# A change to a kernel

A Trainium2 kernel in Tile. Each change is traced through the code before it is run; then its result is given, and at the end why.

## The inputs

From the reference program:

~~~python
D_MODEL = 1024
BATCH = 1
SEQ = 512
DEPTH = 2
DEC_BATCH = 8
DEC_SEQ = 8
PAST_LEN = 2048
PAGE_SIZE = 128
N_META = 16
D_FF = 2816
SSD_HEADS = 8
SSD_HEAD_DIM = 64
SSD_INNER = SSD_HEADS * SSD_HEAD_DIM
SSD_GROUPS = 2
SSD_STATE = 64
SSD_CONV = 4
SSD_CONV_DIM = SSD_INNER + 2 * SSD_GROUPS * SSD_STATE
CHUNK = 128
SB_HEADS = 8
SB_HEAD_DIM = 64
SB_WIDTH = SB_HEADS * SB_HEAD_DIM
BLOCK_Q = 128
D_MIX = SSD_INNER + SB_WIDTH
IN_COLS = SSD_INNER + SSD_CONV_DIM + SSD_HEADS + 3 * SB_WIDTH
EPS = 1e-6
kernel_name = 'hymba_ssd_stickbreaking_macaron_step'
~~~

The reference program's inputs, by name, type and shape:

~~~text
x_prompt: float32 [1, 512, 1024]
x_sample: float32 [8, 8, 1024]
cache_k: float32 [2, 160, 128, 8, 64]
cache_v: float32 [2, 160, 128, 8, 64]
state_ssm: float32 [2, 8, 8, 64, 64]
state_conv: float32 [2, 8, 3, 768]
page_table: int32 [8, 16]
meta_tokens: float32 [16, 1024]
norm_ffn1: float32 [2, 1024]
ffn1_w_gu: float32 [2, 1024, 5632]
ffn1_w_down: float32 [2, 2816, 1024]
norm_mix: float32 [2, 1024]
w_in: float32 [2, 1024, 2824]
conv_w: float32 [2, 4, 768]
conv_b: float32 [2, 768]
dt_bias: float32 [2, 8]
A_log: float32 [2, 8]
D_skip: float32 [2, 8]
ssd_norm: float32 [2, 512]
q_norm: float32 [2, 64]
k_norm: float32 [2, 64]
sb_bias: float32 [2, 8]
sb_out_norm: float32 [2, 512]
w_out: float32 [2, 1024, 1024]
norm_ffn2: float32 [2, 1024]
ffn2_w_gu: float32 [2, 1024, 5632]
ffn2_w_down: float32 [2, 2816, 1024]
~~~

## The kernel

This version passes the check below. Parts that the changes do not touch are left out, as marked.

~~~python
from contextlib import ExitStack
import numpy as np
import concourse.bass as bass
import concourse.tile as tile
from concourse import mybir
F32 = mybir.dt.float32
F32R = mybir.dt.float32r
BF16 = mybir.dt.bfloat16
I32 = mybir.dt.int32
AF = mybir.ActivationFunctionType
ALU = mybir.AluOpType
PSUM = bass.MemoryType.PSUM
# ... lines 13 to 16 left out
NTOK = 592
NPHYS = 160
BIG = -30000.0
CHUNKS = [(0, 16), (16, 128), (144, 128), (272, 128), (400, 128), (528, 64)]
def const_arrays():
    p = np.arange(128)
    f = np.float32
# ... lines 24 to 30 stand in the diff
        for m in range(4):
            for h in range(8):
                hb[32 * q + h, m] = (p // 64 + 2 * m == h)
    c["hb"] = hb
    bs = np.zeros((128, 128))
# ... lines 36 to 38 left out
    t8 = np.zeros((128, 64))
    o8 = np.zeros((128, 64))
    q64 = np.arange(64)
    same = q64[:, None] // 8 == q64[None, :] // 8
    t8[:64] = same & (q64[:, None] <= q64[None, :])
    o8[:64] = same
    c["tri8"] = t8
# ... lines 46 to 52 stand in the diff
    dsel = np.zeros((128, 8))
    for h in range(8):
        dsel[h, h] = 1.0
# ... lines 56 to 64 left out
    same = q64[:, None] // 8 == q64[None, :] // 8
# ... lines 66 to 85 left out
class Kern:
    def __init__(self, tc, ctx, I, O, CA, CM):
        self.tc, self.nc, self.I, self.O = tc, tc.nc, I, O
        self.CA, self.CM = CA, CM
        pool = lambda name, bufs, **kw: ctx.enter_context(tc.tile_pool(name=name, bufs=bufs, **kw))
        self.cp = pool("cp", 1)
        self.ap = pool("ap", 14)
        self.xp = pool("xp", 1)
# ... lines 94 to 100 stand in the diff
        self.pq = pool("pq", 1, space=PSUM)
        self.pm = pool("pm", 2, space=PSUM)
        self.dr = pool("dr", 1, space=DRAM)
    def cst(self, shape, name, dt=F32):
        return self.cp.tile(shape, dt, name=name)
    def act(self, name, shape=None, dt=F32):
        return self.ap.tile(shape or [128, NTOK], dt, name=name, tag="a")
    def tmp(self, name, shape=None, dt=F32):
        return self.tp.tile(shape or [128, 620], dt, name=name, tag="t")
    XTAGS = ["dec", "dec", "hx", "hx", "e2", "xd", "xe", "yt"]
# ... lines 111 to 117 stand in the diff
        return self.xp.tile(shape, F32, name=name, tag=tag, bufs=self.XTAGS.count(tag))
    def xtiles(self):
        self.X = [self.xp.tile([128, NTOK], F32, name=f"x{k}", tag=t, bufs=self.XTAGS.count(t))
# ... lines 121 to 128 stand in the diff
        return self.pg.tile(shape or [128, 512], F32, name=name, tag="g")
    def pair(self, name):
        return [self.bank(f"{name}{h}") for h in range(2)]
    def own(self, tag, shape):
        return self.pq.tile(shape, F32, name=tag, tag=tag)
    def mis(self, shape, name="mis"):
        return self.pm.tile(shape, F32, name=name, tag="pm")
    def cols(self, c0, n):
        self.c0, self.n = c0, n
        self.c1 = c0 + 2 * n
    def hv(self, t):
        return t[:, self.c0:self.c1].rearrange("p (a n) -> p a n", a=2)
# ... lines 141 to 143 left out
    def times_r(self, ps, t, P=128):
# ... lines 145 to 147 left out
    def setup(self):
        nc, I = self.nc, self.I
# ... lines 150 to 155 left out
        self.ident = self.c_ident
# ... lines 157 to 167 left out
        self.eps = self.cst([128, 1], "eps")
        nc.vector.memset(self.eps, 1e-6)
        self.XH, self.XL = [None] * KD, [None] * KD
# ... lines 171 to 176 left out
        for nm, per in rows:
# ... lines 178 to 182 left out
        for nm in ("q_norm", "k_norm"):
# ... lines 184 to 201 left out
        self.hp = self.cst([128, 48], "hp")
        for i, nm in enumerate(("dt_bias", "A_log", "sb_bias")):
# ... lines 204 to 208 left out
        self.nb = self.cst([128, 16], "nb")
# ... lines 210 to 225 left out
        pt = I["page_table"]
        for g in range(16):
            nc.sync.dma_start(ptk[8 * g:8 * g + 8, :], pt[:, g].partition_broadcast(8))
        ptr = pt.rearrange("b (a x) -> x (b a)", x=4)
        for x in range(4):
            nc.sync.dma_start(ptv[32 * x:32 * x + 32, :], ptr[x].partition_broadcast(32))
        kf = self.cst([128, 8], "kf")
        vf = self.cst([128, 32], "vf")
        nc.vector.tensor_copy(kf, ptk)
        nc.vector.tensor_copy(vf, ptv)
# ... lines 236 to 255 stand in the diff
        self.Cbd = [self.cst([128, 2, 128], f"cbd{i}") for i in range(1)]
        for t in self.Cbd:
            nc.gpsimd.memset(t, 0.0)
        self.car = [self.cst([2, 4, 4, 8], f"car{i}") for i in range(2)]
        for t in self.car:
            nc.gpsimd.memset(t, 1.0)
        self.zero = self.cst([128, 1], "zero")
# ... lines 263 to 267 left out
    def load_x(self):
        nc, I = self.nc, self.I
        self.xtiles()
        src = [(I["meta_tokens"], 16, 0)]
        xp = I["x_prompt"][0]
# ... lines 273 to 311 left out
        self.XH[k], self.XL[k] = self.half("mh"), self.half("ml")
# ... lines 313 to 319 left out
        self.XH[k], self.XL[k] = self.half("xh"), self.half("xl")
# ... lines 321 to 330 left out
    def rsqrt(self, out, v):
# ... lines 332 to 336 left out
        nc.vector.scalar_tensor_tensor(out, v, 1.5, out, ALU.add, ALU.mult)
    def norm_end(self):
        nc = self.nc
        a, b = self.c0, self.c1
        ps = self.pair("nps")
# ... lines 342 to 348 stand in the diff
        self.rsqrt(R[:, a:b], rv[:, a:b])
        self.R = R
    def raw(self, src, r0, nk, c0, ncol):
        t = self.wp.tile([128, 4, 256], F32, name="raw", tag="raw")
        self.nc.sync.dma_start(t[:, 0:nk, 0:ncol],
                               src[r0:r0 + nk * 128, c0:c0 + ncol].rearrange("(k p) c -> p k c", p=128))
# ... lines 355 to 357 left out
        hi = self.wp.tile([128, 4, 128], F32R, name="whi", tag="whi")
# ... lines 359 to 371 left out
    def gemm(self, src, r0, nk, c0, XH, XL, done, wide=2):
        kcs = []
        k = 0
        while k < nk:
            n = min(4, nk - k)
            kcs.append((k, n))
            k += n
        raws = {}
        def part(k, n, m, ps):
            if k not in raws:
                raws[k] = self.raw(src, r0 + k * 128, n, c0, wide * 128)
            hi, lo = self.split(raws[k], n, m)
            self.mm3(ps, hi, lo, n, XH[k:], XL[k:], k == 0, k + n == nk)
        for m in range(wide):
            ps = self.pair("g")
            for k, n in kcs:
                part(k, n, m, ps)
            done(m, ps)
    def ffn(self, wgu, wdn, after):
        nc = self.nc
        a, b = self.c0, self.c1
        R = self.R
        XH, XL = list(self.XH), list(self.XL)
# ... lines 395 to 422 left out
    def mixer(self, l):
        nc, I, O = self.nc, self.I, self.O
        win = I["w_in"][l]
        R = self.R
        XH, XL = list(self.XH), list(self.XL)
        spill = self.dr.tile([KD, 128, NTOK], F32, name=f"spill{l}")
        for k in range(KD):
            nc.sync.dma_start(spill[k], self.X[k])
        self.l = l
        q = self.headed(win, 1288, "q_norm", "q")
        self.past_prepare(q)
# ... lines 434 to 448 stand in the diff
        if l == 1:
            self.cols(16, 288)
        self.mix_ssd()
        self.mix_sb(OT)
# ... lines 453 to 457 left out
        for half in range(2):
            for mp in range(4):
                def odone(mi, ps):
                    m = 2 * mp + mi
                    x = self.X[m]
                    for p, v in self.each(ps, x):
                        nc.vector.tensor_tensor(v, p, v, ALU.add)
                    if half:
                        self.norm_tile(m, "norm_ffn2", l)
                self.gemm(wo, half * 512, 4, mp * 256, MH[4 * half:], ML[4 * half:], odone)
        self.norm_end()
# ... lines 469 to 491 stand in the diff
            ps = self.pair("hb")
            for h in range(2):
                nc.tensor.matmul(ps[h][:, 0:self.n], self.c_hb[32 * h:32 * h + 32, m * 128:(m + 1) * 128],
                                 r[32 * h:32 * h + 32, 0:self.n], start=True, stop=True)
            for p, v2 in self.each(ps, T[m]):
                nc.vector.scalar_tensor_tensor(v2, v2, g, p, ALU.mult, ALU.mult)
# ... lines 498 to 504 stand in the diff
    def kv_dst(self, nm, b):
        if b < 5:
            n = 128 if b < 4 else 16
            return self.O[nm + "_prompt"][self.l, 0, b * 128:b * 128 + n].rearrange("t h d -> t (h d)"), b * 128, n
        return self.O[nm + "_sample"][self.l].rearrange("b t h d -> (b t) (h d)"), 528, 64
# ... lines 510 to 515 left out
    def values(self, win):
        nc, R = self.nc, self.R
        vt = []
        def done(m, ps):
# ... lines 520 to 524 left out
        self.V = []
# ... lines 526 to 531 left out
    def conv(self, win):
        nc, R, l, I, O = self.nc, self.R, self.l, self.I, self.O
        cs = self.small("cs", [128, 6, 24], bufs=1)
        sc = I["state_conv"][l].rearrange("b t c -> (b t) c")
        ps = self.mis([128, 6, 24], "csp")
        for h in range(2):
            t = self.tmp("cst", [24, 384])
            nc.sync.dma_start(t, sc[:, h * 384:(h + 1) * 384])
            for j in range(3):
                nc.tensor.transpose(ps[:, 3 * h + j, :], t[:, j * 128:(j + 1) * 128], self.ident[0:24, 0:24])
        nc.vector.tensor_copy(cs, ps)
        co = self.small("co", [128, 6, 27], bufs=1)
        self.XC = []
# ... lines 545 to 559 stand in the diff
            for t in range(1, 4):
                nc.vector.scalar_tensor_tensor(acc[:, 0:616], u[:, t:t + 616], w[t], acc[:, 0:616], ALU.mult, ALU.add)
            nc.scalar.activation(u[:, 0:616], acc[:, 0:616], AF.Sigmoid)
            xc = self.act("xc")
            nc.vector.tensor_tensor(xc[:, 0:528], acc[:, 0:528], u[:, 0:528], ALU.mult)
            av = acc[:, 531:619].rearrange("p (s c) -> p s c", c=11)[:, :, 0:8]
            uv = u[:, 531:619].rearrange("p (s c) -> p s c", c=11)[:, :, 0:8]
            nc.vector.tensor_tensor(xc[:, 528:592].rearrange("p (s c) -> p s c", c=8), av, uv, ALU.mult)
# ... lines 568 to 579 stand in the diff
        nc, R, l = self.nc, self.R, self.l
        rw = self.small("dtr", [128, 8, 8], bufs=1)
        nc.sync.dma_start(rw, win[:, 1280:1288].rearrange("(k p) c -> p k c", p=128))
# ... lines 583 to 589 stand in the diff
            wt.append(t)
        ps = self.pair("dtp")
        for k in range(KD):
            for i, x in enumerate((self.XH[k], self.XL[k])):
                for h in range(2):
                    nc.tensor.matmul(ps[h][:, 0:self.n], wt[k // 4][:, k % 4, :], self.hv(x)[:, h, :],
# ... lines 596 to 598 left out
        pt = self.mis([128, 6, 8], "dtt")
        nc.vector.memset(pt, 0.0)
        for c, (t0, L) in enumerate(CHUNKS):
            nc.tensor.matmul(pt[0:L, c, :], df[0:64, t0:t0 + L], self.c_dsel[0:64, :], start=True, stop=True)
        sm = lambda n: self.small(n, [128, 6, 8], bufs=1)
        x, e, t, t2, p, self.dt, self.dA = (sm(n) for n in ("dx", "de", "dtn", "dt2", "dp", "dtv", "dA"))
# ... lines 605 to 607 left out
        nc.scalar.activation(e, e, AF.Exp, scale=-1.0)
# ... lines 609 to 618 left out
        nc.vector.tensor_tensor(self.dA, self.dt, bc(self.nA[:, l * 8:l * 8 + 8]), ALU.mult)
    def scan(self):
        nc, l, I, O = self.nc, self.l, self.I, self.O
        hT = self.small("hT", [128, 256], bufs=1)
        for c, (t0, L) in enumerate(CHUNKS):
            self.chunk(c, t0, L, hT)
            if c == 4:
# ... lines 626 to 632 stand in the diff
                    for b in range(2):
                        nc.sync.dma_start(dst[a, :, b], ho[64 * a:64 * a + 64, b, :].rearrange("p (g n) -> p g n", g=2))
    def chunk(self, c, t0, L, hT):
        nc, l, I, O = self.nc, self.l, self.I, self.O
        XC = self.XC
        smp = c == 5
        tri = self.c_tri8[0:64, :] if smp else self.c_tri[0:L, 0:L]
# ... lines 640 to 651 stand in the diff
        nc.vector.tensor_tensor(te[0:L], pc[0:L, 8:16], csn[0:L], ALU.add)
        nc.scalar.activation(te[0:L], te[0:L], AF.Exp)
# ... lines 654 to 666 stand in the diff
        dec = []
        for g in range(2):
            pd = self.mis([128, 4, L], "pd")
            nc.tensor.matmul(pd[0:L], self.m_id[0:L, 0:L], msk.unsqueeze(1).to_broadcast([L, 4, L]), start=True, stop=False)
            for h in range(4):
                nc.tensor.matmul(pd[0:L, h, :], dA[:, 4 * g + h:4 * g + h + 1].to_broadcast([L, L]), tri,
                                 start=False, stop=(h == 3))
            d = self.ssd("dec", [128, 4, L])
            for h in range(4):
                nc.scalar.activation(d[0:L, h, :], pd[0:L, h, :], AF.Exp, bias=csn[0:L, 4 * g + h:4 * g + h + 1])
# ... lines 677 to 683 stand in the diff
            nc.vector.tensor_tensor(dec[g][0:L], dec[g][0:L], pS[0:L, g, :].unsqueeze(1).to_broadcast([L, 4, L]), ALU.mult)
        px = self.mis([128, 8, 64], "px")
        for j in range(4):
            nc.tensor.transpose(px[0:L, 2 * j:2 * j + 2, :].rearrange("p a d -> p (a d)"), XC[j][:, t0:t0 + L], self.ident)
        xd = self.ssd("xd", [128, 8, 64])
# ... lines 689 to 702 stand in the diff
                self.sample_state(pO, cb, E2, bt, xe)
            else:
                for b in range(2):
                    nc.tensor.matmul(pO[:, b, :, 0:L], hT[:, b * 128:(b + 1) * 128], cb[:, :, 0:L], start=True, stop=True)
            yt = self.ssd("yt", [128, 4, 128])
# ... lines 708 to 713 stand in the diff
        if not smp:
            pt2 = self.mis([128, 256], "pst")
            for g in range(2):
                nc.tensor.matmul(pt2[64 * g:64 * g + 64, :], bt[0:L, 64 * g:64 * g + 64],
                                 xe[0:L, 4 * g:4 * g + 4, :].rearrange("p h d -> p (h d)"), start=True, stop=True)
            if c == 0:
                nc.vector.tensor_copy(hT, pt2)
            else:
                for g in range(2):
                    hg = hT[64 * g:64 * g + 64, :].rearrange("p (h d) -> p h d", h=4)
# ... lines 724 to 728 left out
    def sample_state(self, pO, cb, E2, bt, xe):
        nc, l, I, O = self.nc, self.l, self.I, self.O
        bm = []
        for g in range(2):
            t = self.ssd("bm", [64, 8, 64], "dec")
            nc.vector.tensor_tensor(t, bt[0:64, 64 * g:64 * g + 64].unsqueeze(1).to_broadcast([64, 8, 64]),
                                    self.c_seqm[0:64, :].unsqueeze(2).to_broadcast([64, 8, 64]), ALU.mult)
            bm.append(t)
        Ev = E2.rearrange("p (g b) t -> p b g t", g=2)
        for s2 in range(4):
            H0 = self.ssd("h0", [128, 2, 2, 2, 64], "hx")
            for s in range(2):
# ... lines 741 to 759 stand in the diff
                dst = O["ssm_sample"][l, 2 * s2 + s].rearrange("(g b a) p n -> (a p) g b n", g=2, b=2)
                for g in range(2):
                    nc.sync.dma_start(dst[:, g], H0[:, s, :, g, :])
    def normed(self, tiles, groups, gains, inv, k0):
        nc = self.nc
        a, b, n = self.c0, self.c1, self.n
        ss = self.mis([128, 296], "gs")
        for g, grp in enumerate(groups):
            for i, m in enumerate(grp):
                s = self.tmp("gsq")
# ... lines 770 to 776 stand in the diff
        v = self.tmp("gv", [128, 296])
        nc.scalar.activation(v[0:P, 0:n], ss[0:P, 0:n], AF.Identity, scale=inv, bias=self.eps[0:P])
        self.rsqrt(r[0:P, 0:n], v[0:P, 0:n])
        for g, grp in enumerate(groups):
            ps = self.pair("gb")
            for h in range(2):
                r0 = 64 * g + 32 * h
                nc.tensor.matmul(ps[h][:, 0:n], self.c_bsel[r0:r0 + 32, :], r[r0:r0 + 32, 0:n], start=True, stop=True)
            for m in grp:
                t = tiles[m]
# ... lines 787 to 806 stand in the diff
        self.normed(OT, [(0, 1, 2, 3)], lambda m: self.pcl("sb_out_norm", self.l, m), 1.0 / 512, 4)
    def sigmoids(self, be, st, z, bias, nbias):
        nc = self.nc
        nc.scalar.activation(be, z, AF.Sigmoid, scale=0.125, bias=bias)
        nc.scalar.activation(st, z, AF.Sigmoid, scale=-0.125, bias=nbias)
    def stay(self, st, rows, a, b):
        sv = st[0:rows, a + 1:b][:, ::-1]
        self.nc.vector.tensor_tensor_scan(sv, sv, self.zero[0:rows].to_broadcast([rows, b - a - 1]), 1.0, ALU.mult, ALU.add)
# ... lines 815 to 855 stand in the diff
        for hp in range(2):
            r0 = 64 * hp
            z = self.pair("z4")
            for m in range(4):
                for sgm in range(2):
                    nc.tensor.matmul(z[sgm][32 * m:32 * m + 32, 0:264], q[m][r0:r0 + 64, 496:528],
                                     k[m][r0:r0 + 64, 264 * sgm:264 * sgm + 264], start=True, stop=(sgm == 0),
# ... lines 863 to 869 stand in the diff
            self.stay(st, 128, 0, 528)
            nc.vector.tensor_tensor(be[:, 0:527], be[:, 0:527], st[:, 1:528], ALU.mult)
# ... lines 872 to 878 stand in the diff
            po = z[1][:, 256:320].rearrange("p (m q) -> p m q", m=4)
            for m in range(4):
                h = 2 * m + hp
                for kb in range(5):
                    if kb < 4:
                        lh, rh = V[kb][:, h * 64:(h + 1) * 64], wt[:, kb * 128 + 32 * m + 16:kb * 128 + 32 * m + 32]
# ... lines 885 to 888 left out
    def new_keys(self, q, k):
# ... lines 890 to 893 left out
        for hp in range(2):
            z = self.bank("zn", [64, 4, 64])
            r0 = 64 * hp
# ... lines 897 to 903 left out
        be = self.ssd("ben", [64, 8, 64], "xd")
        st = self.ssd("stn", [64, 8, 64], "xe")
        nc.scalar.activation(be, zs, AF.Sigmoid, scale=0.125)
        nc.scalar.activation(st, zs, AF.Sigmoid, scale=-0.125)
        for h in range(8):
            sv = st[:, h, 1:64][:, ::-1]
            nc.vector.tensor_tensor_scan(sv, sv, self.zero[0:64].to_broadcast([64, 63]), 1.0, ALU.mult, ALU.add)
        nc.vector.tensor_tensor(be[:, :, 0:63], be[:, :, 0:63], st[:, :, 1:64], ALU.mult)
        tot = self.small("totn", [64, 8], bufs=1)
        nc.vector.tensor_tensor(tot, st[:, :, 0], st[:, :, 1], ALU.mult)
        tb = self.ssd("tb", [64, 8, 64], "yt")
        nc.vector.tensor_copy(tb, tot.unsqueeze(2).to_broadcast([64, 8, 64]))
        pt = self.bank("ptn", [128, 4, 64])
# ... lines 917 to 935 stand in the diff
        for blk in range(4):
            ps = self.bank("rep", [128, 4, 64])
            for m in range(4):
# ... lines 939 to 941 left out
        self.oP = self.cp.tile([128, 4, 64], F32, name="oP", tag="oP")
    def past(self):
        for s in range(8):
            self.past_seq(s)
    def past_seq(self, s):
# ... lines 947 to 953 stand in the diff
        for half in range(2):
            sc = self.own("sc", [128, 2, 256])
# ... lines 956 to 962 stand in the diff
                    kns.append(kn.rearrange("p (t c) -> p t c", t=2))
                for quad in range(2):
                    kt = self.kv.tile([128, 4, 8, 32], F32, name="kt", tag="kt")
                    for u in range(2):
                        nc.vector.transpose(kt[:, 2 * u:2 * u + 2].rearrange("p t h i -> p t (h i)"),
                                            kns[u][:, :, 256 * quad:256 * quad + 256])
# ... lines 969 to 981 left out
        wts = []
        for quad in range(2):
# ... lines 984 to 986 left out
            pw = self.own("pw", [128, 4, 128])
            for cc in range(4):
                nc.tensor.transpose(pw[:, cc, :], be[quad][:, cc:512:4], self.ident)
            wt = self.kv.tile([128, 4, 16, 8], F32, name="wt", tag="wt")
# ... lines 991 to 999 left out
        nc.vector.tensor_tensor(car[:, 0], tv[:, 1], car[:, 1], ALU.mult)
        p2 = pw[:, 1, 0:2]
        nc.tensor.transpose(p2, car.rearrange("s a h q -> s (a h q)"), self.ident[0:2, 0:2])
# ... lines 1003 to 1025 stand in the diff
            for i in range(2):
                nc.tensor.matmul(pf[:, 2 * quad + i, :], obs[quad][:, i * 128:(i + 1) * 128], self.c_sel8, start=True, stop=True)
        nc.vector.tensor_copy(self.oP[:, :, 8 * s:8 * s + 8], pf)
    def run(self):
        I = self.I
# ... lines 1031 to 1054 left out
def build(nc, inputs):
    arrays, I, O = {}, {}, {}
# ... lines 1057 to 1059 left out
    for name, a in given.items():
        arrays["in_" + name] = a
        I[name] = nc.dram_tensor("in_" + name, a.shape, mybir.dt.from_np(a.dtype), kind="ExternalInput").ap()
    for name, shape in _OUTS:
        O[name] = nc.dram_tensor("out_" + name, shape, F32, kind="ExternalOutput").ap()
# ... lines 1065 to 1075 left out
~~~

## The check

Each version is built for the chip and then run in the instruction-level simulator with its race detector on. The run must end, and the outputs must be finite and agree with the reference within bounds. A version can fail by a data race, a semaphore race, a deadlock, NaN or inf, wrong values, a read of memory that it has not written, or a refusal by the build. The simulator fills memory that was never written with NaN and refuses most reads of bytes that still belong to an earlier tile. Tile gives a tile its slot at its first write; tiles of one tag take their slots in the order in which the code first writes them, while other ready work may be reordered; a deadlock over slots is found when the kernel is built.

## Change 1, to the kernel above

~~~diff
--- before.py
+++ after.py
@@ -24,7 +24,7 @@
     a32 = np.arange(32)
     c = {}
     c["ident"] = np.eye(128)
-    c["ones"] = np.ones((128, 128))
+    c["ones"] = np.ones((128, 1))
     c["qsel"] = np.stack([(p[:, None] // 64 + 2 * m == np.arange(32)[None, :]) for m in range(4)], 1)
     hb = np.zeros((128, 4, 128))
     for q in range(4):
@@ -46,7 +46,7 @@
     c["one8"] = o8
     c["srep"] = p[:, None] % 32 == p[None, :] % 32
     c["sel8"] = (p[:, None] % 8 == np.arange(8)[None, :])
-    c["mko"] = ((p[:, None] // 8) % 4 == np.arange(256)[None, :] // 64)
+    c["mko"] = ((p[:, None] // 8) % 4 == np.arange(4)[None, :])
     sm = np.zeros((128, 8))
     sm[:64] = q64[:, None] // 8 == np.arange(8)[None, :]
     c["seqm"] = sm
@@ -94,7 +94,6 @@
         self.hp_ = pool("xh", 16)
         self.wp = pool("wp", 3)
         self.tp = pool("tp", 6)
-        self.pp = pool("pp", 2)
         self.kv = pool("kv", 2)
         self.sm = pool("sm", 2)
         self.pg = pool("pg", 3, space=PSUM)
@@ -111,7 +110,7 @@
     def hidden(self, name):
         self.nh = (getattr(self, "nh", 0) + 1) % 16
         if self.nh < 2:
-            return self.kv.tile([128, NTOK], F32R, name=name, tag="kn")
+            return self.kv.tile([128, NTOK], F32R, name=name, tag="kn", bufs=6)
         return self.ap.tile([128, NTOK], F32R, name=name, tag="a")
     def ssd(self, name, shape, tag=None):
         tag = tag or name
@@ -121,8 +120,6 @@
                   for k, t in enumerate(self.XTAGS)]
     def half(self, name, dt=F32R, shape=None):
         return self.hp_.tile(shape or [128, NTOK], dt, name=name, tag="xh")
-    def att(self, name, shape=None):
-        return self.pp.tile(shape or [128, 528], F32, name=name, tag="p")
     def small(self, name, shape, dt=F32, bufs=None):
         return self.sm.tile(shape, dt, name=name, tag=name, bufs=bufs)
     def bank(self, name, shape=None):
@@ -236,20 +233,21 @@
         nc.vector.tensor_scalar(kf, kf, 128.0, self.c_koff, ALU.mult, ALU.add)
         nc.vector.tensor_scalar(vf, vf, 128.0, self.c_voff, ALU.mult, ALU.add)
         nc.vector.tensor_scalar(kf, kf, 0.5, None, ALU.mult)
+        nc.vector.tensor_scalar(vf, vf, 0.5, None, ALU.mult)
         self.kidx, self.vidx = [], []
         for l in range(2):
             ki = self.cst([128, 8, 8], f"ki{l}", I32)
             nc.vector.scalar_tensor_tensor(ki, kf.unsqueeze(2).to_broadcast([128, 8, 8]), float(l * NPHYS * 64),
                                            self.c_kt16[:, 0:8].unsqueeze(1).to_broadcast([128, 8, 8]),
                                            ALU.add, ALU.add)
-            vi = self.cst([128, 32, 4], f"vi{l}", I32)
-            nc.vector.scalar_tensor_tensor(vi, vf.unsqueeze(2).to_broadcast([128, 32, 4]), float(l * NPHYS * 128),
-                                           self.c_kt16[:, 0:4].unsqueeze(1).to_broadcast([128, 32, 4]),
+            vi = self.cst([128, 32, 2], f"vi{l}", I32)
+            nc.vector.scalar_tensor_tensor(vi, vf.unsqueeze(2).to_broadcast([128, 32, 2]), float(l * NPHYS * 64),
+                                           self.c_kt16[:, 0:2].unsqueeze(1).to_broadcast([128, 32, 2]),
                                            ALU.add, ALU.add)
             self.kidx.append(ki)
             self.vidx.append(vi)
         self.kflat = I["cache_k"].rearrange("l n (x k) h d -> (l n x) (k h d)", k=2)
-        self.vflat = I["cache_v"].rearrange("l n k h d -> (l n k) (h d)")
+        self.vflat = I["cache_v"].rearrange("l n (x k) h d -> (l n x) (k h d)", k=2)
         self.QBD = [self.cst([128, 16, 4, 8], f"qbd{i}") for i in range(1)]
         for t in self.QBD:
             nc.gpsimd.memset(t, 0.0)
@@ -342,7 +340,7 @@
         rv = self.tmp("rv")
         av = self.hv(self.acc)
         for h in range(2):
-            nc.tensor.matmul(ps[h][:, 0:self.n], self.c_ones, av[:, h, :], start=True, stop=True)
+            nc.tensor.matmul(ps[h][:, 0:self.n], self.c_ones.to_broadcast([128, 128]), av[:, h, :], start=True, stop=True)
         for p, v in self.each(ps, rv):
             nc.scalar.activation(v, p, AF.Identity, scale=1.0 / D, bias=self.eps)
         R = self.cp.tile([128, NTOK], F32, name="R", tag="R")
@@ -434,15 +432,18 @@
         self.past()
         self.conv(win)
         self.dts(win)
+        self.scan()
         k = self.headed(win, 1800, "k_norm", "k")
         self.k_out(k)
-        self.scan()
-        self.gates(win, XH, XL)
+        self.gate_in(win)
         self.values(win)
         OT = q
         self.prompt_tail(q, k)
         self.new_keys(q, k)
+        self.gates()
         self.prompt_attn(q, k, OT)
+        nc.vector.tensor_tensor(self.oP, self.oP, self.tn, ALU.mult)
+        nc.vector.tensor_tensor(self.oP, self.oP, self.on, ALU.add)
         for m in range(4):
             nc.gpsimd.tensor_copy(OT[m][:, 512:528], self.tail[:, m, :])
             nc.gpsimd.tensor_copy(OT[m][:, 528:592], self.oP[:, m, :])
@@ -469,23 +470,23 @@
     def headed(self, win, c0, gain, nm):
         nc, R, l = self.nc, self.R, self.l
         T = []
-        ss = self.mis([64, 296], "ss")
         def done(m, ps):
             t = self.act(nm)
             self.times_r(ps, t)
+            T.append(t)
+        for p in range(2):
+            self.gemm(win, 0, 8, c0 + p * 256, self.XH, self.XL, done)
+        ss = self.bank("ss")
+        for i, t in enumerate(T):
             s = self.tmp("hsq")
             nc.scalar.activation(s[:, self.c0:self.c1], t[:, self.c0:self.c1], AF.Square)
             sv = self.hv(s)
-            i = len(T)
             for h in range(2):
                 nc.tensor.matmul(ss[32 * h:32 * h + 32, 0:self.n], self.c_qsel[:, 32 * i:32 * i + 32], sv[:, h, :],
                                  start=(i == 0), stop=(i == 3))
-            T.append(t)
-        for p in range(2):
-            self.gemm(win, 0, 8, c0 + p * 256, self.XH, self.XL, done)
         r = self.tmp("hr", [64, 296])
         v = self.tmp("hv", [64, 296])
-        nc.scalar.activation(v[:, 0:self.n], ss[:, 0:self.n], AF.Identity, scale=1.0 / 64, bias=self.eps[0:64])
+        nc.scalar.activation(v[:, 0:self.n], ss[0:64, 0:self.n], AF.Identity, scale=1.0 / 64, bias=self.eps[0:64])
         self.rsqrt(r[:, 0:self.n], v[:, 0:self.n])
         g = self.pcl(gain, l, 0)
         for m in range(4):
@@ -498,7 +499,7 @@
         return T
     def tok_major(self, tiles, c, n, out):
         nc = self.nc
-        ps = self.mis([128, 512], "tm")
+        ps = self.bank("tm")
         for m in range(4):
             nc.tensor.transpose(ps[0:n, m * 128:(m + 1) * 128], tiles[m][:, c:c + n], self.ident)
         nc.scalar.activation(out[0:n, :], ps[0:n, :], AF.Copy)
@@ -545,15 +546,15 @@
         def done(m, ps):
             j = len(self.XC)
             u = self.tmp("u")
-            nc.gpsimd.memset(u[:, 0:3], 0.0)
+            nc.vector.memset(u[:, 0:3], 0.0)
             us = u[:, 531:619].rearrange("p (s c) -> p s c", c=11)
             nc.vector.tensor_tensor(u[:, 3:299], ps[0][:, 0:296], R[:, 0:296], ALU.mult)
             nc.vector.tensor_tensor(u[:, 299:531], ps[1][:, 0:232], R[:, 296:528], ALU.mult)
             nc.vector.tensor_tensor(us[:, :, 3:11], ps[1][:, 232:296].rearrange("p (s c) -> p s c", c=8),
                                     R[:, 528:592].rearrange("p (s c) -> p s c", c=8), ALU.mult)
-            nc.gpsimd.tensor_copy(us[:, :, 0:3], cs[:, j, :].rearrange("p (s c) -> p s c", c=3))
-            nc.gpsimd.tensor_copy(co[:, j, 0:3], u[:, 528:531])
-            nc.gpsimd.tensor_copy(co[:, j, 3:27].rearrange("p (s c) -> p s c", c=3), us[:, :, 8:11])
+            nc.vector.tensor_copy(us[:, :, 0:3], cs[:, j, :].rearrange("p (s c) -> p s c", c=3))
+            nc.scalar.activation(co[:, j, 0:3], u[:, 528:531], AF.Copy)
+            nc.scalar.activation(co[:, j, 3:27].rearrange("p (s c) -> p s c", c=3), us[:, :, 8:11], AF.Copy)
             acc = self.tmp("cacc")
             w = [self.pcl("conv_w", l, t * 6 + j) for t in range(4)]
             nc.scalar.activation(acc[:, 0:616], u[:, 0:616], AF.Identity, scale=w[0], bias=self.pcl("conv_b", l, j))
@@ -568,12 +569,12 @@
             self.XC.append(xc)
         for p in range(3):
             self.gemm(win, 0, 8, 512 + p * 256, self.XH, self.XL, done)
-        ps = self.pair("cop")
-        for j in range(6):
-            nc.tensor.transpose(ps[j // 3][0:27, (j % 3) * 128:(j % 3) * 128 + 128], co[:, j, :], self.ident)
         for h in range(2):
-            t = self.tmp("cot", [27, 384])
-            nc.vector.tensor_copy(t, ps[h][0:27, 0:384])
+            ps = self.mis([128, 512], "cop")
+            for j in range(3):
+                nc.tensor.transpose(ps[0:27, j * 128:j * 128 + 128], co[:, 3 * h + j, :], self.ident)
+            t = self.ssd("cot", [27, 384], "yt")
+            nc.vector.tensor_copy(t, ps[0:27, 0:384])
             nc.sync.dma_start(O["conv_prompt"][l, 0][:, h * 384:(h + 1) * 384], t[0:3, :])
             nc.sync.dma_start(O["conv_sample"][l].rearrange("b t c -> (b t) c")[:, h * 384:(h + 1) * 384], t[3:27, :])
     def dts(self, win):
@@ -583,7 +584,7 @@
         wt = []
         for h in range(2):
             t = self.wp.tile([128, 4, 128], F32R, name="whi", tag="whi")
-            nc.gpsimd.memset(t.bitcast(F32), 0.0)
+            nc.vector.memset(t.bitcast(F32), 0.0)
             s = rw[:, 4 * h:4 * h + 4, :]
             nc.scalar.activation(t[:, :, 0:8], s, AF.Copy)
             nc.vector.tensor_tensor(t[:, :, 32:40], s, t[:, :, 0:8].bitcast(F32), ALU.subtract)
@@ -626,7 +627,7 @@
                 ps = self.mis([128, 2, 128], "hps")
                 for b in range(2):
                     nc.tensor.transpose(ps[:, b, :], hT[:, b * 128:(b + 1) * 128], self.ident)
-                ho = self.tmp("ho", [128, 2, 128])
+                ho = self.ssd("ho", [128, 2, 128], "yt")
                 nc.vector.tensor_copy(ho, ps)
                 dst = O["ssm_prompt"][l, 0].rearrange("(g b a) p n -> a p b g n", g=2, b=2)
                 for a in range(2):
@@ -640,12 +641,13 @@
         msk = self.m_n8d[0:64, :] if smp else self.m_nd[0:L, 0:L]
         dA = self.dA[0:L, c, :]
         dt = self.dt[0:L, c, :]
-        pc = self.mis([128, 16], "pc")
+        pb = self.mis([128, 512], "pc")
+        pc, pt, pB = pb[:, 0:16], pb[0:8, 16:144], pb[:, 144:272]
         nc.tensor.matmul(pc[0:L, 0:8], tri, dA, start=True, stop=True)
         if smp:
             nc.tensor.matmul(pc[0:L, 8:16], self.c_one8[0:64, :], dA, start=True, stop=True)
         else:
-            nc.tensor.matmul(pc[:, 8:16], self.c_ones[0:L, :], dA, start=True, stop=True)
+            nc.tensor.matmul(pc[:, 8:16], self.c_ones[0:L].to_broadcast([L, 128]), dA, start=True, stop=True)
         csn = self.small("csn", [128, 8])
         te = self.small("te", [128, 8])
         nc.vector.tensor_scalar(csn[0:L], pc[0:L, 0:8], -1.0, None, ALU.mult)
@@ -654,13 +656,12 @@
         if not smp:
             cd = self.small("cd", [128, 8])
             nc.scalar.activation(cd, pc[:, 8:16], AF.Exp)
-        pt = self.mis([8, 128], "pct")
         nc.tensor.matmul(pt[:, 0:L], dA, tri, start=True, stop=True)
         cst = self.small("cst8", [8, 128], bufs=1)
         nc.vector.tensor_copy(cst[:, 0:L], pt[:, 0:L])
         E2 = self.ssd("e2", [128, 4, 128])
         if c > 0:
-            pe = self.bank("pe", [128, 4, 128])
+            pe = self.mis([128, 4, 128], "pe")
             for j in range(4):
                 nc.tensor.matmul(pe[:, j, 0:L], self.c_hb[0:8, j * 128:(j + 1) * 128], cst[:, 0:L], start=True, stop=True)
             nc.scalar.activation(E2[:, :, 0:L], pe[:, :, 0:L], AF.Exp)
@@ -677,7 +678,7 @@
             dec.append(d)
         cb = self.Cbd[0]
         for g in range(2):
-            nc.gpsimd.tensor_copy(cb[64 * g:64 * g + 64, g, 0:L], XC[5][64 * g:64 * g + 64, t0:t0 + L])
+            nc.scalar.copy(cb[64 * g:64 * g + 64, g, 0:L], XC[5][64 * g:64 * g + 64, t0:t0 + L])
         pS = self.mis([128, 2, L], "pS")
         nc.tensor.matmul(pS[0:L], XC[4][:, t0:t0 + L], cb[:, :, 0:L], start=True, stop=True)
         for g in range(2):
@@ -689,14 +690,9 @@
         nc.vector.tensor_tensor(xd[0:L], px[0:L], dt.unsqueeze(2).to_broadcast([L, 8, 64]), ALU.mult)
         xe = self.ssd("xe", [128, 8, 64])
         nc.vector.tensor_tensor(xe[0:L], xd[0:L], te[0:L].unsqueeze(2).to_broadcast([L, 8, 64]), ALU.mult)
-        pB = self.mis([128, 128], "pB")
         nc.tensor.transpose(pB[0:L, :], XC[4][:, t0:t0 + L], self.ident)
         bt = self.small("bt", [128, 128], bufs=1)
         nc.vector.tensor_copy(bt[0:L], pB[0:L])
-        pY = self.bank("pY", [128, 4, 128])
-        for h in range(8):
-            nc.tensor.matmul(pY[64 * (h % 2):64 * (h % 2) + 64, h // 2, 0:L], xd[0:L, h, :],
-                             dec[h // 4][0:L, h % 4, :], start=True, stop=True)
         if c > 0:
             pO = self.mis([128, 2, 2, 128], "pO")
             if smp:
@@ -708,6 +704,11 @@
             yv = yt.rearrange("p (g b) t -> p g b t", g=2)[:, :, :, 0:L]
             nc.vector.tensor_tensor(yv, pO[:, :, :, 0:L].rearrange("p b g t -> p g b t"),
                                     E2.rearrange("p (g b) t -> p g b t", g=2)[:, :, :, 0:L], ALU.mult)
+        pY = self.mis([128, 4, 128], "pY")
+        for h in range(8):
+            nc.tensor.matmul(pY[64 * (h % 2):64 * (h % 2) + 64, h // 2, 0:L], xd[0:L, h, :],
+                             dec[h // 4][0:L, h % 4, :], start=True, stop=True)
+        if c > 0:
             nc.vector.tensor_tensor(yt[:, :, 0:L], yt[:, :, 0:L], pY[:, :, 0:L], ALU.add)
         else:
             yt = pY
@@ -741,19 +742,21 @@
                 src = I["state_ssm"][l, 2 * s2 + s].rearrange("(g b a) p n -> (a p) g b n", g=2, b=2)
                 for g in range(2):
                     nc.sync.dma_start(H0[:, s, :, g, :], src[:, g])
-            pq = self.bank("pq", [128, 4, 2, 64])
-            for j in range(4):
-                nc.tensor.matmul(pq[:, j], xe[0:64, 2 * j:2 * j + 2, :].rearrange("p a d -> p (a d)"),
-                                 bm[j // 2][:, 2 * s2:2 * s2 + 2, :], start=True, stop=True)
             for s in range(2):
                 t0 = 8 * (2 * s2 + s)
-                ph = self.bank("ph", [128, 2, 128])
+                ph = self.mis([128, 2, 128], "ph")
                 for b in range(2):
                     nc.tensor.transpose(ph[:, b, :], H0[:, s, b].rearrange("p g n -> p (g n)"), self.ident)
                 hs = self.small("hs", [128, 2, 128], bufs=1)
                 nc.scalar.activation(hs, ph, AF.Copy)
                 for b in range(2):
                     nc.tensor.matmul(pO[:, b, :, t0:t0 + 8], hs[:, b, :], cb[:, :, t0:t0 + 8], start=True, stop=True)
+            pq = self.mis([128, 4, 2, 64], "pq")
+            for j in range(4):
+                nc.tensor.matmul(pq[:, j], xe[0:64, 2 * j:2 * j + 2, :].rearrange("p a d -> p (a d)"),
+                                 bm[j // 2][:, 2 * s2:2 * s2 + 2, :], start=True, stop=True)
+            for s in range(2):
+                t0 = 8 * (2 * s2 + s)
                 cde = Ev[:, :, :, t0 + 7]
                 nc.vector.tensor_tensor(H0[:, s], H0[:, s], cde.unsqueeze(3).to_broadcast([128, 2, 2, 64]), ALU.mult)
                 nc.vector.tensor_tensor(H0[:, s], H0[:, s], pq[:, :, s, :].rearrange("p (g b) n -> p b g n", g=2), ALU.add)
@@ -770,7 +773,7 @@
                 nc.scalar.activation(s[:, a:b], tiles[m][:, a:b], AF.Square)
                 for h in range(2):
                     r0 = 64 * g + 32 * h
-                    nc.tensor.matmul(ss[r0:r0 + 32, 0:n], self.c_ones[:, 0:32], self.hv(s)[:, h, :],
+                    nc.tensor.matmul(ss[r0:r0 + 32, 0:n], self.c_ones.to_broadcast([128, 32]), self.hv(s)[:, h, :],
                                      start=(i == 0), stop=(i == len(grp) - 1), skip_group_check=True)
         P = 64 * len(groups)
         r = self.tmp("gr", [128, 296])
@@ -787,20 +790,26 @@
                 for p, v2 in self.each(ps, t):
                     nc.vector.scalar_tensor_tensor(v2, v2, gains(m), p, ALU.mult, ALU.mult)
                 self.split_f(t, k0 + m)
-    def gates(self, win, XH, XL):
-        nc = self.nc
-        a, b = self.c0, self.c1
-        done_ = [0]
+    def gate_in(self, win):
+        nc = self.nc
+        self.zd = self.dr.tile([4, 128, NTOK], F32, name=f"zd{self.l}")
+        n = [0]
         def done(m, ps):
-            y = self.XC[done_[0]]
-            done_[0] += 1
-            z, s = self.tmp("z"), self.tmp("zsg")
+            z = self.tmp("zi")
             self.times_r(ps, z)
-            nc.scalar.activation(s[:, a:b], z[:, a:b], AF.Sigmoid)
-            nc.vector.tensor_tensor(z[:, a:b], z[:, a:b], s[:, a:b], ALU.mult)
-            nc.vector.tensor_tensor(y[:, a:b], y[:, a:b], z[:, a:b], ALU.mult)
+            nc.sync.dma_start(self.zd[n[0]], z[:, 0:NTOK])
+            n[0] += 1
         for p in range(2):
-            self.gemm(win, 0, 8, p * 256, XH, XL, done)
+            self.gemm(win, 0, 8, p * 256, self.XH, self.XL, done)
+    def gates(self):
+        nc = self.nc
+        for m in range(4):
+            y = self.XC[m]
+            z, s = self.tmp("z", [128, NTOK]), self.tmp("zsg", [128, NTOK])
+            nc.sync.dma_start(z, self.zd[m])
+            nc.scalar.activation(s, z, AF.Sigmoid)
+            nc.vector.tensor_tensor(z, z, s, ALU.mult)
+            nc.vector.tensor_tensor(y, y, z, ALU.mult)
     def mix_ssd(self):
         self.normed(self.XC, [(0, 1), (2, 3)], lambda m: self.pcl("ssd_norm", self.l, m), 1.0 / 256, 0)
     def mix_sb(self, OT):
@@ -815,41 +824,53 @@
     def prompt_attn(self, q, k, OT):
         i = 0
         for m in range(4):
-            for hp in range(2):
-                for blocks in ((3,), (2, 0), (1,)):
-                    self.head_blocks(q, k, OT, m, hp, blocks, i)
-                    i += 1
-    def head_blocks(self, q, k, OT, m, hp, blocks, i):
+            for blocks in ((3,), (2, 0), (1,)):
+                self.pair_blocks(q, k, OT, m, blocks, i)
+                i += 1
+    EARLY = ["g", "g", "pm", "g", "pm"]
+    LATE = ["g", "sc", "pm", "pw", "g", "po", "g", "pm"]
+    def zbank(self, i):
+        t = self.EARLY[i % 5] if i < 10 else self.LATE[(i - 10) % 8]
+        pool = self.pg if t == "g" else self.pm if t == "pm" else self.pq
+        return pool.tile([128, 512], F32, name="z", tag=t)
+    def pair_blocks(self, q, k, OT, m, blocks, i):
         nc, l, V = self.nc, self.l, self.V
-        h, r0 = 2 * m + hp, 64 * hp
-        tag = ("dec", "hx", "p")[i % 3]
-        alloc = (lambda nm: self.att(nm, [128, 512])) if tag == "p" else (lambda nm: self.ssd(nm, [128, 512], tag))
-        z = self.bank("z")
+        z = [self.zbank(2 * i + hp) for hp in range(2)]
         o = 0
         seg = []
         for b in blocks:
-            n = 128 * (b + 1)
-            nc.tensor.matmul(z[:, o:o + n], q[m][r0:r0 + 64, 128 * b:128 * b + 128], k[m][r0:r0 + 64, 0:n],
-                             start=True, stop=False, skip_group_check=True)
-            nc.tensor.matmul(z[:, o + n - 128:o + n], self.m_id, self.m_ns, start=False, stop=True, skip_group_check=True)
-            seg.append((b, o, n))
-            o += n
-        be, st = alloc("be"), alloc("st")
-        c = 8 * l + h
-        self.sigmoids(be[:, 0:o], st[:, 0:o], z[:, 0:o], self.hp[:, 32 + c:33 + c], self.nb[:, c:c + 1])
+            seg.append((b, o, 128 * (b + 1)))
+            o += 128 * (b + 1)
         for b, s0, n in seg:
-            self.stay(st, 128, s0, s0 + n)
-            nc.vector.tensor_tensor(be[:, s0:s0 + n - 1], be[:, s0:s0 + n - 1], st[:, s0 + 1:s0 + n], ALU.mult)
-        for kb in range(o // 128):
-            nc.tensor.transpose(z[:, kb * 128:(kb + 1) * 128], be[:, kb * 128:(kb + 1) * 128], self.ident)
-        wt = self.kv.tile([128, 512], F32, name="wp", tag="wp", bufs=1)
-        nc.scalar.activation(wt[:, 0:o], z[:, 0:o], AF.Copy)
+            for hp in range(2):
+                r0 = 64 * hp
+                nc.tensor.matmul(z[hp][:, s0:s0 + n], q[m][r0:r0 + 64, 128 * b:128 * b + 128], k[m][r0:r0 + 64, 0:n],
+                                 start=True, stop=False, skip_group_check=True)
+            for hp in range(2):
+                nc.tensor.matmul(z[hp][:, s0 + n - 128:s0 + n], self.m_id, self.m_ns, start=False, stop=True,
+                                 skip_group_check=True)
+        be, st, wt = [], [], []
+        for hp in range(2):
+            e, s = self.half("be", F32, [128, 512]), self.half("st", F32, [128, 512])
+            c = 8 * l + 2 * m + hp
+            self.sigmoids(e[:, 0:o], s[:, 0:o], z[hp][:, 0:o], self.hp[:, 32 + c:33 + c], self.nb[:, c:c + 1])
+            for b, s0, n in seg:
+                self.stay(s, 128, s0, s0 + n)
+                nc.vector.tensor_tensor(e[:, s0:s0 + n - 1], e[:, s0:s0 + n - 1], s[:, s0 + 1:s0 + n], ALU.mult)
+            for kb in range(o // 128):
+                nc.tensor.transpose(z[hp][:, kb * 128:(kb + 1) * 128], e[:, kb * 128:(kb + 1) * 128], self.ident)
+            w = self.kv.tile([128, 512], F32, name="wp", tag="wp", bufs=3)
+            nc.scalar.activation(w[:, 0:o], z[hp][:, 0:o], AF.Copy)
+            wt.append(w)
         for b, s0, n in seg:
-            zo = z[r0:r0 + 64, 128 * b:128 * b + 128]
             for kb in range(b + 1):
-                nc.tensor.matmul(zo, V[kb][:, h * 64:(h + 1) * 64], wt[:, s0 + kb * 128:s0 + kb * 128 + 128],
-                                 start=(kb == 0), stop=(kb == b))
-            nc.vector.tensor_copy(OT[m][r0:r0 + 64, 128 * b:128 * b + 128], zo)
+                for hp in range(2):
+                    h = 2 * m + hp
+                    nc.tensor.matmul(z[hp][64 * hp:64 * hp + 64, 128 * b:128 * b + 128], V[kb][:, h * 64:(h + 1) * 64],
+                                     wt[hp][:, s0 + kb * 128:s0 + kb * 128 + 128], start=(kb == 0), stop=(kb == b))
+            for hp in range(2):
+                r = slice(64 * hp, 64 * hp + 64)
+                nc.vector.tensor_copy(OT[m][r, 128 * b:128 * b + 128], z[hp][r, 128 * b:128 * b + 128])
     def prompt_tail(self, q, k):
         nc, l, V = self.nc, self.l, self.V
         self.tail = self.small("tail", [128, 4, 16], bufs=1)
@@ -863,7 +884,7 @@
                                      skip_group_check=True)
             nc.tensor.matmul(z[1][:, 232:264], self.m_id, self.m_n4, start=False, stop=True, skip_group_check=True)
             c = 2 * l + hp
-            be, st = self.att("be4"), self.att("st4")
+            be, st = self.half("be4", F32, [128, 528]), self.half("st4", F32, [128, 528])
             for sgm in range(2):
                 v = slice(264 * sgm, 264 * sgm + 264)
                 self.sigmoids(be[:, v], st[:, v], z[sgm][:, 0:264], self.bt4[:, c:c + 1], self.bt4[:, 4 + c:5 + c])
@@ -872,7 +893,7 @@
             for kb in range(4):
                 nc.tensor.transpose(z[0][:, kb * 128:(kb + 1) * 128], be[:, kb * 128:(kb + 1) * 128], self.ident)
             nc.tensor.transpose(z[1][0:16, 0:128], be[:, 512:528], self.ident)
-            wt = self.kv.tile([128, 512], F32, name="wp", tag="wp", bufs=1)
+            wt = self.kv.tile([128, 512], F32, name="wp", tag="wp", bufs=3)
             nc.scalar.activation(wt, z[0], AF.Copy)
             w5 = self.small("w5", [16, 128], bufs=1)
             nc.scalar.activation(w5, z[1][0:16, 0:128], AF.Copy)
@@ -917,19 +938,20 @@
         for m in range(4):
             nc.tensor.matmul(pt[:, m, :], tb[:, 2 * m:2 * m + 2, :].rearrange("p a d -> p (a d)"), self.ident[0:64, 0:64],
                              start=True, stop=True)
+        self.tn = self.small("tn", [128, 4, 64], bufs=1)
+        self.on = self.small("on", [128, 4, 64], bufs=1)
+        nc.scalar.activation(self.tn, pt, AF.Copy)
         pw = self.bank("pwn", [64, 8, 64])
         for h in range(8):
             nc.tensor.transpose(pw[:, h, :], be[:, h, :], self.ident[0:64, 0:64])
-        wt = self.kv.tile([128, 512], F32, name="wp", tag="wp", bufs=1)
+        wt = self.kv.tile([128, 512], F32, name="wp", tag="wp", bufs=3)
         wv = wt[0:64, :].rearrange("p (h q) -> p h q", h=8)
         nc.scalar.activation(wv, pw, AF.Copy)
         po = self.bank("pon", [128, 4, 64])
         for h in range(8):
             nc.tensor.matmul(po[64 * (h % 2):64 * (h % 2) + 64, h // 2, :], self.V[5][0:64, h * 64:(h + 1) * 64],
                              wv[:, h, :], start=True, stop=True)
-        t = self.oP
-        nc.vector.tensor_tensor(t, t, pt, ALU.mult)
-        nc.vector.tensor_tensor(t, t, po, ALU.add)
+        nc.scalar.activation(self.on, po, AF.Copy)
     def past_prepare(self, q):
         nc = self.nc
         self.rep = self.cp.tile([128, 4, 4, 64], F32, name="rep", tag="rep")
@@ -947,7 +969,7 @@
         nc, l = self.nc, self.l
         qbd = self.QBD[0]
         for a in range(4):
-            nc.gpsimd.tensor_copy(qbd[32 * a:32 * a + 32, :, a, :].rearrange("p (b m) q -> p b m q", b=4),
+            nc.scalar.copy(qbd[32 * a:32 * a + 32, :, a, :].rearrange("p (b m) q -> p b m q", b=4),
                                   self.rep[32 * a:32 * a + 32, :, :, 8 * s:8 * s + 8])
         be = [self.kv.tile([128, 512], F32, name="pbe", tag="pb", bufs=4) for _ in range(2)]
         st = [self.kv.tile([128, 512], F32, name="pst", tag="pb", bufs=4) for _ in range(2)]
@@ -956,7 +978,7 @@
             for tb in range(2):
                 kns = []
                 for u in range(2):
-                    kn = self.kv.tile([128, 1024], F32, name="kn", tag="kn")
+                    kn = self.kv.tile([128, 1024], F32, name="kn", tag="kn", bufs=6)
                     i = 4 * half + 2 * tb + u
                     nc.gpsimd.indirect_dma_start(kn, None, self.kflat,
                                                  bass.IndirectOffsetOnAxis(ap=self.kidx[l][:, s, i:i + 1], axis=0))
@@ -1003,23 +1025,28 @@
         cq = self.small("cq", [128, 2])
         nc.vector.tensor_copy(cq, p2)
         po = self.own("po", [128, 2, 256])
-        for cc in range(4):
+        for e in range(2):
             vs = []
             for a in range(4):
-                v = self.kv.tile([128, 512], F32, name="v", tag="v", bufs=6)
+                v = self.kv.tile([128, 2, 512], F32, name="v", tag="kn", bufs=6)
                 i = s * 4 + a
-                nc.gpsimd.indirect_dma_start(v, None, self.vflat,
-                                             bass.IndirectOffsetOnAxis(ap=self.vidx[l][:, i, cc:cc + 1], axis=0))
+                nc.gpsimd.indirect_dma_start(v.rearrange("p k c -> p (k c)"), None, self.vflat,
+                                             bass.IndirectOffsetOnAxis(ap=self.vidx[l][:, i, e:e + 1], axis=0))
                 vs.append(v)
-            for quad in range(2):
-                for a in range(4):
-                    nc.tensor.matmul(po[32 * a:32 * a + 32, quad, :], wts[quad][:, a, 4 * cc:4 * cc + 4].rearrange("p h q -> p (h q)"),
-                                     vs[a][:, 256 * quad:256 * quad + 256], start=(cc == 0 and quad == 0),
-                                     stop=(cc == 3 and quad == 1), skip_group_check=True)
+            for j in range(2):
+                cc = 2 * e + j
+                for quad in range(2):
+                    for a in range(4):
+                        nc.tensor.matmul(po[32 * a:32 * a + 32, quad, :],
+                                         wts[quad][:, a, 4 * cc:4 * cc + 4].rearrange("p h q -> p (h q)"),
+                                         vs[a][:, j, 256 * quad:256 * quad + 256], start=(cc == 0 and quad == 0),
+                                         stop=(cc == 3 and quad == 1), skip_group_check=True)
         obs = []
         for quad in range(2):
             ob = self.small("ob", [128, 256], bufs=2)
-            nc.vector.scalar_tensor_tensor(ob, po[:, quad], cq[:, quad:quad + 1], self.c_mko, ALU.mult, ALU.mult)
+            nc.vector.scalar_tensor_tensor(ob.rearrange("p (h d) -> p h d", h=4), po[:, quad].rearrange("p (h d) -> p h d", h=4),
+                                           cq[:, quad:quad + 1], self.c_mko.unsqueeze(2).to_broadcast([128, 4, 64]),
+                                           ALU.mult, ALU.mult)
             obs.append(ob)
         pf = po[:, 0, 0:32].rearrange("p (m q) -> p m q", m=4)
         for quad in range(2):
~~~

### Trace

1. The diff, hunk by hunk.
 - `ones` becomes [128,1] and `mko` [128,4].
 - Pool `pp` and `att` go. Tag `kn` gets `bufs=6`.
 - `vf` is halved, `vidx` becomes [128,32,2], and `vflat` rows hold two tokens.
 - `norm_end`, `chunk` and `normed` broadcast `c_ones`.
 - The mixer runs `scan` before k. `gate_in` stores to DRAM tile `zd` and `gates` runs later. The `oP` update moves after attention.
 - `headed` takes `ss` from tag `g` after its gemms. `tok_major` uses `g`.
 - `conv` and `dts` swap engines. `cop` moves to `pm`; `cot` and `ho` move to ssd tag `yt`.
 - `chunk`: `pc`, `pt`, `pB` share one `pm` bank. `pe` and `pY` move to `pm`, and `pY` moves below the `pO` block.
 - `sample_state`: `ph` and `pq` move to `pm`, `pq` after the `ph` loop.
 - Attention works on head pairs, with z over tags g/pm/sc/pw/po, be/st in `xh`, and `wp` at 3 buffers.
 - `new_keys` writes `tn` and `on`. `past_seq` gathers V in pairs under tag `kn`, and `mko` is broadcast.

2. `c_ones.to_broadcast([128, 128])` is an SBUF stationary operand with a zero free step. In `chunk` the slice `c_ones[0:L]` keeps partitions 0..L-1, so K=L and M=128. Each row still holds 1.0, so the sums are the same. `mko` column h is tested against (p//8)%4, and unsqueeze plus broadcast gives 64 copies per head, equal to the old `arange(256)//64`.

3. Does the V gather name the right tokens? The old row was page*128 + voff + cc. `wts` take `be[quad][:, cc:512:4]`, so partition p carries tokens 4p+cc, and within a page voff would be 4(p%32). Halved, this is page*64 + 2(p%32) + e, and half-row j is token 4(p%32)+2e+j, that is cc=2e+j. For e=0,j=0 cc=0; for e=1,j=1 cc=3. The layer offset 160*64 matches 64 double rows a page. The definitions of `voff` and `kt16` are left out; the old use with cc 0..3 agrees with this. `start=(cc == 0 and quad == 0)` is still met first in each quadrant.

4. Slots of `kn` (6): K holds two per `tb` and V holds four per `e`. For e=1 two slots are free and the other two come back when the e=0 matmuls, which need only `wts` and the gathers, have read. In `hidden`, nh values 0 and 1 take two. No cycle arises here.

5. Space: kn +16384, v -12288, wp +4096, tn/on +2048, pp -4224, ones -508, mko -1008, vi -512. That is +3988 bytes a partition before padding. The full total needs constants and small tiles whose lines are left out, so it cannot be formed.

6. `headed`: `ss` takes one of three `g` banks, and the pair `hb` takes the other two. The squares read finished T tiles. Quadrants 0 and 1 each start at i=0. This closes on `stop=(i == 3)` before `ss[0:64, 0:self.n]` is read.

7. The shared `pb` bank: the `pc` matmuls, `pt` and `pB` are each single start/stop groups in columns 0:16, 16:144 and 144:272. The Trainium skill's PSUM page says `first_mm` clears bits and not data, so earlier columns stay readable. `pb` holds one of two `pm` slots until `bt` is copied. Meanwhile pe, pd, pd, pS and px pass one at a time through the other, each evacuated before the next. For chunks 0 to 4 this flows: pO (from chunk 1 on), then pY, then pst.

8. Middle trip, c=2: `dec[0]` and `dec[1]` fill both slots of tag `dec`, because `XTAGS` lists "dec" twice and `ssd` passes `bufs=self.XTAGS.count(tag)`. `pO` for a non-sample chunk needs only `hT` and `cb`, then `yt`, then `pY` reads both dec tiles and frees them. Nothing waits backwards.

9. Last trip, c=5: does anything between the dec writes and `pY` need tag `dec`? With `smp` true, the block `if c > 0:` calls `self.sample_state(pO, cb, E2, bt, xe)`. Its first work is `t = self.ssd("bm", [64, 8, 64], "dec")`, written by the vector `tensor_tensor` for g=0 and g=1. Both slots still belong to chunk 5's `dec[0]` and `dec[1]`. Their last readers are the `pY` matmuls with `dec[h // 4][0:L, h % 4, :]`, which the diff moved below this call. In the old code `pY` stood above it, so the slots were released first.

10. Could the scheduler lift `pY` over `sample_state` to break this? `pY` is now `self.mis([128, 4, 128], "pY")`, tag `pm`. Tiles of one tag are first written in code order, here pO, then for s2=0 ph, ph, pq, then three more such rounds, then pY. The first write of `pq` is a matmul whose moving operand is `bm[j // 2][:, 2 * s2:2 * s2 + 2, :]`, so it needs `bm`. The chain is: `bm` waits for `dec[0]` to be released, that waits for the `pY` matmuls, `pY` waits for its turn after `pq`, and `pq` waits for `bm`. It closes on itself.
 Even were that order lax, `pO` would hold one `pm` slot until `yv`. The stated order alone already settles the cycle.

11. Might `bm` avoid the wait by another buffer? `ssd` sets `tag = tag or name`, so the given "dec" is used, with bufs 2. Neither the `ssd` hunk context nor `XTAGS` is altered. Chunk 5 is reached in both layers because `CHUNKS` has six entries. The cycle appears first in layer 0.

12. Remaining places, briefly. `cot` and `ho` in tag `yt` are copied out by DMA before the next `yt`. `gate_in` fills all 592 columns since `cols` is narrowed only after attention, and `gates` reads the same `zd[m]`. `be`/`st` in `xh` come after `values`, the last printed reader of XH/XL. In `pair_blocks`, each segment's mask matmul precedes the next segment's start in the same bank, and the output groups for hp 0 and 1 lie in separate tiles. `OT` column block b is written after q's block b was read. `tn` and `on` are written in `new_keys` before the moved `oP` update.

13. Weighing: the index change, bank sharing and attention pairing all close. The one finding is the slot cycle in chunk 5 between `bm` (tag `dec`), `pq`, `pY` (tag `pm`) and the `dec` tiles, and it does not depend on timing. Slot allocation happens when the kernel is built, so the forecast is that the build reports a deadlock. A space refusal is the lesser alternative, since its total is unseen.

Verdict before the run: it deadlocks (chance of passing: 3 in 100).

### Result

The version deadlocked.

~~~text
DeadlockException: Deadlock detected!
Tile h0_8119 (needed by I-8120, InstDMACopy from kernel.py::744) is waiting for a slot of tag 'hx' of pool 'xp' (bufs=2); all of that tag's slots are held by h0_8055, h0_8087.
Tile bm_8051 (needed by I-8052, InstTensorTensor from kernel.py::735) is waiting for a slot of tag 'dec' of pool 'xp' (bufs=2); all of that tag's slots are held by dec_8016, dec_8027.
Tile whi_10015 (needed by I-10017, InstActivation from kernel.py::359) is waiting for a slot of tag 'whi' (without tag= or offset=, a tile's tag is its name) of pool 'wp' (bufs=3); all of that tag's slots are held by whi_9917, whi_9949, whi_9983.
Tile raw_10179 (needed by I-10180, InstDMACopy from kernel.py::351) is waiting for a slot of tag 'raw' (without tag= or offset=, a tile's tag is its name) of pool 'wp' (bufs=3); all of that tag's slots are held by raw_10047, raw_10113, raw_9981.
Tile z_9656 (needed by I-9658, InstMatmult from kernel.py::847) is waiting for a slot of tag 'sc' of pool 'pq' (bufs=1); all of that tag's slots are held by z_9502.
Tile z_9696 (needed by I-9698, InstMatmult from kernel.py::847) is waiting for a slot of tag 'pw' of pool 'pq' (bufs=1); all of that tag's slots are held by z_9534.
Tile z_9746 (needed by I-9748, InstMatmult from kernel.py::847) is waiting for a slot of tag 'po' of pool 'pq' (bufs=1); all of that tag's slots are held by z_9574.
Tile zs_9204 (needed by I-9211, InstTensorTensor from kernel.py::924) is waiting for a slot of tag 'e2' of pool 'xp' (bufs=1); all of that tag's slots are held by e2_8003.
If the tiles on a line above must be live at the same time, raise bufs= for their tag or give some of them another tag.
  line 1100, in kernel: arrays = build(nc, inputs)
  line 1092, in build: with tile.TileContext(nc) as tc:
~~~

## Trying a fix

Steps 9 and 10 found this fault: `bm_8051` (line 735) waits for tag `dec`, held by `dec_8016` and `dec_8027`. `h0_8119` stalls behind it. A repair must run and evacuate `pY` before `sample_state`, because `pO` and `ph` need both `pm` slots.

~~~diff
--- before.py
+++ after.py
@@ -694,5 +694,11 @@
         bt = self.small("bt", [128, 128], bufs=1)
         nc.vector.tensor_copy(bt[0:L], pB[0:L])
+        pY = self.mis([128, 4, 128], "pY")
+        for h in range(8):
+            nc.tensor.matmul(pY[64 * (h % 2):64 * (h % 2) + 64, h // 2, 0:L], xd[0:L, h, :],
+                             dec[h // 4][0:L, h % 4, :], start=True, stop=True)
         if c > 0:
+            yt = self.ssd("yt", [128, 4, 128])
+            nc.vector.tensor_copy(yt[:, :, 0:L], pY[:, :, 0:L])
             pO = self.mis([128, 2, 2, 128], "pO")
             if smp:
@@ -701,14 +707,7 @@
                 for b in range(2):
                     nc.tensor.matmul(pO[:, b, :, 0:L], hT[:, b * 128:(b + 1) * 128], cb[:, :, 0:L], start=True, stop=True)
-            yt = self.ssd("yt", [128, 4, 128])
-            yv = yt.rearrange("p (g b) t -> p g b t", g=2)[:, :, :, 0:L]
-            nc.vector.tensor_tensor(yv, pO[:, :, :, 0:L].rearrange("p b g t -> p g b t"),
-                                    E2.rearrange("p (g b) t -> p g b t", g=2)[:, :, :, 0:L], ALU.mult)
-        pY = self.mis([128, 4, 128], "pY")
-        for h in range(8):
-            nc.tensor.matmul(pY[64 * (h % 2):64 * (h % 2) + 64, h // 2, 0:L], xd[0:L, h, :],
-                             dec[h // 4][0:L, h % 4, :], start=True, stop=True)
-        if c > 0:
-            nc.vector.tensor_tensor(yt[:, :, 0:L], yt[:, :, 0:L], pY[:, :, 0:L], ALU.add)
+            ev = E2.rearrange("p (g b) t -> p g b t", g=2)[:, :, :, 0:L]
+            nc.vector.tensor_tensor(ev, pO[:, :, :, 0:L].rearrange("p b g t -> p g b t"), ev, ALU.mult)
+            nc.vector.tensor_tensor(yt[:, :, 0:L], yt[:, :, 0:L], E2[:, :, 0:L], ALU.add)
         else:
             yt = pY
~~~

The copy into `yt` frees `pY`, and its matmuls free both `dec` slots, before `bm`. Then `pO` keeps one `pm` slot while `ph` and `pq` alternate in the other. `E2` is overwritten only after `sample_state` has read it, and no tile or byte is added. Left-out readers of `yt` and a later fault hidden by the deadlock remain the risks, so a pass is likely but not sure. Chance of passing: 77 in 100.

The patched version passed the check.

The pass confirms the forecast: no later fault stood behind the deadlock, and the build accepted the space; the patched version was not run on a chip. The patch cures the fault for the check. It gives up the change's placing of `pY` below `pO`, and it adds a copy in chunks 1 to 5, although only the `sample_state` call of chunk 5 needs the new place. The try's "must run and evacuate `pY`" is too strict: `pY` above the call in tag `g`, as in the first kernel, needs no evacuation before the call, and a `bm` in a tag of its own would break this cycle too. That the left-out readers of `yt` allow this was a guess.

## Why change 1 failed

A slot is released only after the last use of its tile, here a read, and tiles of one tag are first written in code order; the second rule is the check's. Here the last reader's own output, `pY`, queues in tag `pm` behind the `pq` tiles, which are filled from the waiting `bm`. In the first kernel `pY` stood above the `sample_state` call, in tag `g`, so this cycle could not arise.

On a chip. The build stops while the instructions are being ordered, so no program exists and nothing reaches a chip.

The trace in hindsight. The forecast of the trace was right; steps 9 and 10 decided it.

Step 10 is false in "here pO, then for s2=0 ph, ph, pq": `pO` is first written by the matmul after the first `ph` transpose and the `hs` copy, so the order is ph, pO, ph, pq. `pY` still comes last.

Step 12 is false in "`values`, the last printed reader of XH/XL": the lines in `values` that could read them are left out, and the last printed reader in the mixer before attention is the gemm in `gate_in`.

Step 3 leaned on left-out `voff` and `kt16`, step 12 on left-out `times_r`. The build stop settled none of this. The pass of the patched version, which keeps these lines, bears out their values and shows that the space suffices.

To carry over. When a last reader is moved below code that writes tiles of the same tag, count that tag's slots there, and check whether the reader's own output tile must queue, by tag order, behind tiles that this code fills from the waiting ones.
